# A change to a kernel

A Trainium2 kernel in raw Bass. Each change is traced through the code before it is run; then its result is given, and at the end why.

## The inputs

From the reference program:

~~~python
D_MODEL = 1024
BATCH = 1
SEQ = 1024
DEPTH = 2
EPS_RMS = 1e-6
EPS_LN = 1e-5
CONV_K = 4
CHUNK = 128
SSD_HEADS = 16
SSD_HEAD_DIM = 64
D_SSD = SSD_HEADS * SSD_HEAD_DIM
SSD_GROUPS = 2
SSD_STATE = 64
XBC = D_SSD + 2 * SSD_GROUPS * SSD_STATE
SGU_GROUPS = 8
SGU_CH = 128
D_SGU = SGU_GROUPS * SGU_CH
IN_COLS = D_SSD + XBC + SSD_HEADS + 2 * D_SGU
MIX_OUT = D_SSD + D_SGU
LRU_WIDTH = D_MODEL
LRU_HEADS = 8
LRU_BW = LRU_WIDTH // LRU_HEADS
LRU_C = 8.0
MOE_GROUPS = 4
EXPERTS_PER_GROUP = 8
N_EXPERTS = MOE_GROUPS * EXPERTS_PER_GROUP
TOP_K = 2
D_EXPERT = 512
DISPATCH_BLOCK = 128
N_EVEN = (DEPTH + 1) // 2
N_ODD = DEPTH // 2
kernel_name = "hybrid_ssd_sgu_rglru_hmoe"
~~~

The reference program's inputs, by name, type and shape:

~~~text
x: float32 [1, 1024, 1024]
norm_mix: float32 [2, 1024]
norm_ffn: float32 [2, 1024]
norm_final: float32 [1024]
ev_w_in: float32 [1, 1024, 4368]
ev_conv_w: float32 [1, 4, 1280]
ev_conv_b: float32 [1, 1280]
ev_dt_bias: float32 [1, 16]
ev_a_log: float32 [1, 16]
ev_d_skip: float32 [1, 16]
ev_ssd_norm: float32 [1, 1024]
ev_ln_v_g: float32 [1, 1024]
ev_ln_v_b: float32 [1, 1024]
ev_spatial_w: float32 [1, 8, 128, 128]
ev_spatial_b: float32 [1, 8, 128]
ev_w_out: float32 [1, 2048, 1024]
od_w_in: float32 [1, 1024, 2048]
od_conv_w: float32 [1, 4, 1024]
od_conv_b: float32 [1, 1024]
od_w_a: float32 [1, 8, 128, 128]
od_b_a: float32 [1, 1024]
od_w_i: float32 [1, 8, 128, 128]
od_b_i: float32 [1, 1024]
od_lam: float32 [1, 1024]
od_w_out: float32 [1, 1024, 1024]
moe_w_group: float32 [2, 1024, 4]
moe_b_group: float32 [2, 4]
moe_w_expert: float32 [2, 1024, 32]
moe_b_expert: float32 [2, 32]
moe_w1: float32 [2, 32, 1024, 512]
moe_w3: float32 [2, 32, 1024, 512]
moe_w2: float32 [2, 32, 512, 1024]
~~~

## The kernel

This version passes the check below. Parts that the changes do not touch are left out, as marked.

~~~python
from contextlib import ExitStack
import numpy as np
import concourse.bass as bass
from concourse import mybir
F32 = mybir.dt.float32
F32R = mybir.dt.float32r
BF16 = mybir.dt.bfloat16
I32 = mybir.dt.int32
U32 = mybir.dt.uint32
ALU = mybir.AluOpType
ACT = mybir.ActivationFunctionType
AX = mybir.AxisListType.X
P = 128
T = 1024
D = 1024
MT = T // P
KD = D // P
H = 16
# ... lines 19 to 25 left out
NE, EG, GE = 32, 4, 8
F = 512
LRU_C = 8.0
BLK = 128
OVF = (2 * T) // BLK - 1
# ... lines 31 to 43 left out
S_V, S_U, S_Z, S_X2, S_X0, S_A, S_B, S_I, S_O = 0, 2, 4, 6, 7, 9, 11, 13, 17
N_SL0 = 13
CV_CW, CV_CB, CV_SB = 0, 40, 50
CV_OW, CV_OB, CV_BA, CV_BI, CV_LAM, CV_N = 58, 90, 98, 106, 114, 122
NORM_MIX0, LN_G, LN_B, SSD_NORM, NORM_FFN0, NORM_MIX1, NORM_FFN1, NORM_FINAL = range(8)
class Chain:
    def __init__(self, eng, sem):
        self.eng, self.sem, self.n = eng, sem, 0
    def add(self, ins):
        self.n += 1
        ins.then_inc(self.sem, 1)
    def wait(self):
        self.eng.wait_ge(self.sem, self.n)
    def step(self, ins):
        self.add(ins)
        self.wait()
def trunk(nc, A, out):
    with ExitStack() as ctx:
# ... lines 62 to 68 left out
        def at(name, shape, dtype, offset):
            return nc.alloc_sbuf_tensor_at(name, shape, dtype, offset=offset)
        def sem(name):
            return ctx.enter_context(nc.semaphore(name))
# ... lines 73 to 77 left out
        ATH = at("act_t_hi", [P, KD, T], F32R, r_at)
        ATL = at("act_t_lo", [P, KD, T], F32R, r_at + 32768)
        WRAW = at("w_raw", [P, 2, 4, 512], F32, r_raw)
# ... lines 81 to 86 stand in the diff
        XTH = at("moe_xt_hi", [P, KD, P], F32R, r_v + 16384)
        XTL = at("moe_xt_lo", [P, KD, P], F32R, r_v + 20480)
        GTH = at("moe_gt_hi", [P, 4, P], F32R, r_v + 24576)
# ... lines 90 to 92 left out
        CX = [at(f"comb_x{i}", [P, D], F32, r_v + 4096 * i) for i in range(4)]
        CY = [at(f"comb_y{i}", [P, D], F32, r_v + 16384 + 4096 * i) for i in range(4)]
        XD = at("ssd_xd", [P, H, HP], F32, r_whi)
        XDD = at("ssd_xdd", [P, H, HP], F32, r_whi + 4096)
# ... lines 97 to 99 left out
        ZS = [at(f"ssd_z{i}", [P, D], F32, r_wlo + 4096 * i) for i in range(2)]
        YT = at("ssd_t", [P, H, HP], F32, r_wlo + 8192)
        YS = at("ssd_y", [P, H, HP], F32, r_wlo + 12288)
# ... lines 103 to 112 left out
        COLV = small("colvecs", [P, CV_N])
        HROW = small("head_rows", [P, 3, H])
# ... lines 115 to 122 left out
        VPOS = small("ovf_pos", [P, MT, 2])
# ... lines 124 to 135 left out
        XTILE = [scratch("norm", f"x{i}", [P, D]) for i in range(2)]
        HTILE = [scratch("norm", f"h{i}", [P, D]) for i in range(2)]
# ... lines 138 to 141 left out
        WSPT = scratch("uz", "spatial_t", [P, NG, P])
        BCT = [scratch("ssd", n, [P, T]) for n in ("bt", "ct")]
        DT = scratch("ssd", "dt", [P, MT, H])
# ... lines 145 to 151 stand in the diff
        ECL = at("ssd_ecl", [P, MT, H], F32, o_c + 1536)
        ECL2 = at("ssd_ecl2", [P, MT, 8], F32, o_c + 2048)
        NCL = at("ssd_ncl", [P, MT, H], F32, o_c + 2560)
        RES = [scratch("moe", f"res{i}", [P, 512]) for i in range(2)]
        HM = [scratch("moe", f"h{i}", [P, D]) for i in range(2)]
# ... lines 157 to 172 left out
        BK = scratch("route", "bk", [P, MT, 2])
# ... lines 174 to 187 left out
        HN = [scratch("comb", f"h{i}", [P, D]) for i in range(2)]
        OHB = at("ovf_onehot", [P, 2 * MT, P], F32, r_v)
        OXG = at("ovf_xg", [P, D], F32, r_v + 8192)
# ... lines 191 to 194 left out
        OY = at("ovf_y", [P, D], F32, r_v + 22528)
        OIDX = at("ovf_idx", [P, 1], I32, r_v + 26624)
        PS = ctx.enter_context(nc.psum_tensor("psum", [P, 8, 512], F32))
        ZD = nc.dram_tensor("scratch_z", [T, D], F32).ap()
        YG = nc.dram_tensor("scratch_ysgu", [T, D], F32).ap()
        XM = nc.dram_tensor("scratch_xmid", [T, D], F32).ap()
        X2 = nc.dram_tensor("scratch_x2", [T, D], F32).ap()
        HD = nc.dram_tensor("scratch_h", [T, D], F32).ap()
        YB = nc.dram_tensor("scratch_yb", [YROWS, D], F32).ap()
        phase_s = sem("phase_finished")
# ... lines 205 to 211 stand in the diff
        n_sq, n_ms, n_rstd, n_h = sem("norm_sq"), sem("norm_ms"), sem("norm_rstd"), sem("norm_h")
        n_tr, n_hi, n_lo = sem("tile_turned"), sem("turned_hi"), sem("turned_lo")
        x_in = [sem("x_in0"), sem("x_in1")]
        tile_st = [sem("tile_stored0"), sem("tile_stored1")]
        z_st = [sem("z_stored0"), sem("z_stored1")]
        z_in = [sem("z_in0"), sem("z_in1")]
        res_in = [sem("residual_in0"), sem("residual_in1")]
        a_tok, d_tok, p_tok, g_tok = sem("act_step"), sem("dve_step"), sem("pe_step"), sem("pool_step")
        h_st, xm_st = [sem("h_stored0"), sem("h_stored1")], sem("xmid_stored")
        zero_st = sem("zeros_stored")
        r_mm, r_log = sem("router_products"), sem("router_logits")
        m_hi, m_lo, m_unit = sem("moe_hi"), sem("moe_lo"), sem("moe_unit_used")
        m_xtr, m_xhi, m_xlo = sem("moe_x_turned"), sem("moe_x_hi"), sem("moe_x_lo")
        m_silu, m_gmul, m_gtr = sem("moe_silu"), sem("moe_gated"), sem("moe_g_turned")
        m_ghi, m_glo, m_yev = sem("moe_g_hi"), sem("moe_g_lo"), sem("moe_y_out_of_psum")
        y_st = [sem("y_stored0"), sem("y_stored1")]
        xg_in = [sem("xg_in0"), sem("xg_in1")]
        cur_set, gather_go = sem("cur_idx_set"), sem("gather_go")
        o_raw, o_xg, o_yst, o_v, o_a, o_p = ([sem(f"ovf_{n}{i}") for i in range(2)]
                                             for n in ("w_in", "x_in", "y_stored", "dve", "act", "pe"))
        cx_in = [sem(f"comb_x_in{i}") for i in range(4)]
        cy_in = [sem(f"comb_y_in{i}") for i in range(4)]
        c_add = sem("comb_added")
        x2_st = [sem(f"x2_stored{i}") for i in range(4)]
        out_st = [sem(f"out_stored{i}") for i in range(2)]
        l_w = [sem(f"lru_w_in{i}") for i in range(4)]
        l_a, l_v, l_p = sem("lru_act"), sem("lru_tile"), sem("lru_gates")
        l_hi, l_lo, l_taps = sem("lru_hi"), sem("lru_lo"), sem("lru_sp")
        block = ctx.enter_context(nc.Block())
        dve_chain = Chain(nc.vector, dve_ch)
        def finished(eng, k):
            eng.drain().then_inc(phase_s, 1)
            eng.wait_ge(phase_s, 4 * k)
# ... lines 245 to 249 left out
        U_V, U_U, U_Z, U_X, U_A, U_I, U_O = 0, 16, 32, 48, 59, 91, 107
# ... lines 251 to 254 left out
        def dve_mean(dve, q):
            dve.wait_ge(n_sq, sq_index(q))
            nc.vector.tensor_scalar(MS[:, q:q + 1], SS[:, q:q + 1], 1.0 / D, EPS_RMS, ALU.mult, ALU.add).then_inc(n_ms, 1)
# ... lines 258 to 298 left out
        def act_split(act, s):
            w = SLICES[s][3]
            for h in range(2):
                act.wait_ge(raw_in[h], mixer_raw(s))
                if s >= 2:
                    act.wait_ge(pass_done, s - 1)
                nc.scalar.activation(WHI[:, 2 * (s % 2) + h, :, 0:w], WRAW[:, h, :, 0:w], ACT.Copy).then_inc(w_hi_done, 1)
        def dve_split(dve, s):
            w = SLICES[s][3]
            for h in range(2):
                dve.wait_ge(w_hi_done, 2 * s + h + 1)
                slot = 2 * (s % 2) + h
                nc.vector.tensor_tensor(WLO[:, slot, :, 0:w], WRAW[:, h, :, 0:w], WHI[:, slot, :, 0:w].bitcast(F32),
                                        ALU.subtract).then_inc(w_lo_done, 1)
# ... lines 313 to 316 left out
        def pe_token_step(pe, s, m, u, u0):
            if m == 0:
                pe.wait_ge(w_lo_done, 2 * s + 2)
            if u - u0 >= 4:
                pe.wait_ge(step_use, u - 3)
# ... lines 322 to 329 left out
        def pe_chan_step(pe, s, j, u, u0):
            if j == 0:
                pe.wait_ge(w_lo_done, 2 * s + 2)
            if u - u0 >= 2:
                pe.wait_ge(step_use, u - 1)
# ... lines 335 to 346 left out
        def sp_phase0(sp):
            sp.dma_start(CONST[:], A["c_f32"]).then_inc(const_in, 16)
            sp.dma_start(GAM[0][:], A["norm_mix"][0:1, :].to_broadcast([P, D])).then_inc(gain_in[0], 16)
# ... lines 350 to 352 left out
            for r0, src in ((CV_CW, A["ev_conv_w"][0].rearrange("k (j p) -> (k j) p", p=P)),
# ... lines 354 to 360 left out
                sp.dma_start(V[r0:r0 + src.shape[0], 0, 0:P], src).then_inc(vec_in, 16)
            for i, n in enumerate(("ev_dt_bias", "ev_a_log", "ev_d_skip")):
                sp.dma_start(HROW[:, i, :], A[n].to_broadcast([P, H])).then_inc(vec_in, 16)
            for l in range(2):
                sp.dma_start(RB[:, l, 0:EG], A["moe_b_group"][l:l + 1, :].to_broadcast([P, EG])).then_inc(vec_in, 16)
                sp.dma_start(RB[:, l, EG:], A["moe_b_expert"][l:l + 1, :].to_broadcast([P, NE])).then_inc(vec_in, 16)
# ... lines 367 to 405 left out
        def pe_phase0(pe):
# ... lines 407 to 411 left out
            nc.tensor.transpose(PS[:, 5, 0:CV_N], V[0:CV_N, 0, 0:P], IDENT[0:CV_N, 0:CV_N]).then_inc(p_tok, 1)
        def sp_phase1(sp):
            sp.wait_ge(n_h, MT)
            sp.dma_start(GAM[0][:], A["ev_ln_v_b"].to_broadcast([P, D])).then_inc(gain_in[0], 16)
            sp.dma_start(GAM[1][:], A["ev_ln_v_g"].to_broadcast([P, D])).then_inc(gain_in[1], 16)
            sp.wait_ge(phase_s, 4)
# ... lines 418 to 420 left out
        def act_phase1(act):
            act_split(act, 1)
            for m in range(MT):
                act.wait_ge(step_mm, U_V + m + 1)
                nc.scalar.activation(V[:, m, 0:512], PS[:, m % 4, :], ACT.Gelu_apprx_tanh).then_inc(step_use, 1)
            act_split(act, 2)
            for m in range(MT):
                act.wait_ge(step_mm, U_V + 8 + m + 1)
                nc.scalar.activation(V[:, m, 512:1024], PS[:, m % 4, :], ACT.Gelu_apprx_tanh).then_inc(step_use, 1)
        def dve_phase1(dve):
            ch = dve_chain
            dve_split(dve, 1)
            for hb in range(2):
                dve.wait_ge(p_tok, 2 + hb)
                nc.vector.tensor_tensor(WSPT[:, 4 * hb:4 * hb + 4, :], PS[:, 4 + hb, :].rearrange("p (g t) -> p g t", g=4),
                                        UINC.unsqueeze(1).to_broadcast([P, 4, P]), ALU.mult).then_inc(d_tok, 1)
# ... lines 437 to 439 left out
            for m in range(MT):
                dve.wait_ge(step_use, U_V + 8 + m + 1)
# ... lines 442 to 449 left out
                nc.vector.tensor_tensor(V[:, m, :], V[:, m, :], GAM[0][:], ALU.add).then_inc(n_h, 1)
# ... lines 451 to 453 left out
        def dve_spatial(dve, m):
            for hb in range(2):
                dve.wait_ge(p_tok, 4 + 2 * m + hb)
                nc.vector.tensor_tensor(V[:, m, hb * 512:(hb + 1) * 512].rearrange("p (g d) -> p g d", g=4),
                                        PS[:, 4 + hb, :].rearrange("p (g d) -> p g d", g=4),
                                        COLV[:, CV_SB + 4 * hb:CV_SB + 4 * hb + 4].unsqueeze(2).to_broadcast([P, 4, P]),
                                        ALU.add).then_inc(d_tok, 1)
# ... lines 461 to 478 left out
        def pe_spatial(pe, m):
            pe.wait_ge(n_h, Q_LN + m + 1)
            for hb in range(2):
                pe.wait_ge(d_tok, 2 + 2 * (m - 1) + hb + 1 if m else 2)
# ... lines 483 to 486 left out
        def sp_phase2(sp):
            sp.wait_ge(n_h, Q_LN + MT)
            sp.dma_start(GAM[1][:], A["ev_ssd_norm"].to_broadcast([P, D])).then_inc(gain_in[1], 16)
            sp.dma_start(GAM[0][:], A["norm_ffn"][0:1, :].to_broadcast([P, D])).then_inc(gain_in[0], 16)
            for s in (3, 4):
                sp_slice(sp, s)
        def act_phase2(act):
            for n in range(2):
                act_split(act, S_U + n + 1)
                for m in range(MT):
                    u = U_U + 8 * n + m
                    act.wait_ge(step_mm, u + 1)
                    if 8 * n + m >= 2:
                        act.wait_ge(d_tok, D_U + 8 * n + m - 1)
                    nc.scalar.activation(UT[m % 2][:], PS[:, (8 * n + m) % 4, :], ACT.Gelu_apprx_tanh).then_inc(step_use, 1)
        D_U = 18
        def dve_phase2(dve):
            for n in range(2):
                dve_split(dve, S_U + n + 1)
                for m in range(MT):
                    u = U_U + 8 * n + m
                    dve.wait_ge(step_use, u + 1)
                    sl = V[:, m, n * 512:(n + 1) * 512]
                    nc.vector.tensor_tensor(sl, UT[m % 2][:], sl, ALU.mult).then_inc(d_tok, 1)
        def pool_phase2(pool):
            for n in range(2):
                for m in range(MT):
                    pool.wait_ge(d_tok, D_U + 8 * n + m + 1)
# ... lines 515 to 525 left out
        def act_phase3(act):
            for n in range(2):
                act_split(act, S_Z + n + 1)
                for m in range(MT):
# ... lines 530 to 533 left out
                    nc.scalar.activation(UT[m % 2][:], PS[:, j % 4, :], ACT.Silu).then_inc(step_use, 1)
# ... lines 535 to 537 left out
        def pool_phase3(pool):
            for j in range(16):
                n, m = divmod(j, 8)
                pool.wait_ge(step_use, U_Z + j + 1)
# ... lines 542 to 554 left out
        def act_phase4(act):
            act_split(act, 7)
            for j in range(11):
                if j == 3:
                    act_split(act, 8)
                if j == 7:
                    act_split(act, 9)
                if j == 2:
                    act_softplus(act)
                    continue
                t, i = CH_OF[j], j if j < 2 else j - 1
                acc = BCT[j] if j < 2 else CACC[j % 2]
                act.wait_ge(step_mm, U_X + j + 1)
                if j >= 5:
                    act.wait_ge(p_tok, P_X + 2 * (j - 4))
                nc.scalar.activation(acc[:], two_banks(2 * (j % 2)), ACT.Identity, bias=COLV[:, CV_CB + t:CV_CB + t + 1],
                                     scale=COLV[:, CV_CW + 30 + t:CV_CW + 31 + t]).then_inc(a_tok, 1)
                act.wait_ge(step_use, U_X + j + 1)
                nc.scalar.activation(acc[:], acc[:], ACT.Silu).then_inc(a_tok, 1)
        P_X = 19
        D_X = D_U + 16
        def a_count(j):
# ... lines 577 to 583 stand in the diff
            ch.step(nc.vector.reciprocal(z, z))
            ch.step(nc.vector.tensor_tensor(z, z, u, ALU.mult))
            ch.step(nc.vector.tensor_tensor(w, z, z, ALU.mult))
            ch.step(nc.vector.tensor_scalar(u, w, 2.0 / 15, 2.0 / 13, ALU.mult, ALU.add))
            for c in (11, 9, 7, 5, 3, 1):
                ch.step(nc.vector.tensor_tensor(u, u, w, ALU.mult))
                ch.step(nc.vector.tensor_scalar(u, u, 2.0 / c, None, ALU.add))
            ch.step(nc.vector.tensor_tensor(u, u, z, ALU.mult))
        def dve_phase4(dve):
            ch = dve_chain
            dve_split(dve, 7)
            for j in range(11):
                if j == 3:
                    dve_split(dve, 8)
                if j == 7:
# ... lines 599 to 616 stand in the diff
                src = two_banks(2 * (j % 2))
                for tap in (2, 1, 0):
                    sh = 3 - tap
# ... lines 620 to 624 left out
                    else:
                        ins.then_inc(step_use, 1)
# ... lines 627 to 629 left out
        def dve_xs(dve, j):
            for hb in range(2):
                dve.wait_ge(p_tok, P_X + 2 * (j - 3) + hb + 1)
                nc.vector.tensor_copy(V[:, 4 * hb:4 * hb + 4, (j - 3) * P:(j - 2) * P],
                                      PS[:, 4 + hb, :].rearrange("p (m c) -> p m c", m=4)).then_inc(d_tok, 1)
        def pe_phase4(pe):
            for j in range(2):
                pe_chan_step(pe, S_X2, j, U_X + j, U_X)
            pe.wait_ge(step_use, U_X + 1)
# ... lines 639 to 645 left out
            for j in range(3, 12):
# ... lines 647 to 651 left out
                if j >= 4:
                    i = j - 1
                    pe.wait_ge(a_tok, a_count(i))
                    for hb in range(2):
                        if i > 3:
                            pe.wait_ge(d_tok, D_X + 1 + 2 * (i - 4) + hb + 1)
# ... lines 658 to 664 left out
        def sp_phase5(sp):
            sp.wait_ge(phase_s, 4 * 5)
            for m in range(MT):
                if m >= 2:
                    sp.wait_ge(d_tok, D_S1 + DPC * (m - 2) + 12)
# ... lines 670 to 672 left out
        def pe_phase5(pe):
# ... lines 674 to 676 left out
            for m in range(MT):
                d0 = D_S1 + DPC * m
                t = slice(m * P, (m + 1) * P)
                pe.wait_ge(d_tok, d0)
# ... lines 681 to 694 left out
                def y_diag(q):
                    pe.wait_ge(d_tok, d0 + 5 + 2 * q)
# ... lines 697 to 722 left out
        def act_phase5(act):
            act.wait_ge(d_tok, D_S + 1)
            for t in (ECL, ECS):
                nc.scalar.activation(t[:], t[:], ACT.Exp)
            nc.scalar.activation(DEC[:], DEC[:], ACT.Exp).then_inc(a_tok, 1)
            for m in range(MT):
                d0 = D_S1 + DPC * m
                for q in range(4):
                    act.wait_ge(d_tok, d0 + 4 + 2 * q)
                    nc.scalar.activation(EX[q % 2][:], EX[q % 2][:], ACT.Exp).then_inc(a_tok, 1)
                if m:
                    act_turn_hi(act, T_SSD + m - 1, m - 1)
                act.wait_ge(d_tok, d0 + 12)
                act_square(Q_SSD + m, YS[:].rearrange("p h n -> p (h n)"), V[:, m, :])
            act_turn_hi(act, T_SSD + MT - 1, MT - 1)
        def dve_phase5(dve):
# ... lines 739 to 746 left out
            nc.vector.tensor_tensor(DEC[:], ECL[:], CSC[:], ALU.subtract).then_inc(d_tok, 1)
            dve.wait_ge(a_tok, A_S1)
            ch.step(nc.vector.tensor_copy(ECL2[0:64], ECL[0:64, :, 0:8]))
            nc.vector.tensor_copy(ECL2[64:128], ECL[64:128, :, 8:16]).then_inc(d_tok, 1)
            flat = lambda t: t[:].rearrange("p h n -> p (h n)")
            for m in range(MT):
                d0, p0, a0 = D_S1 + DPC * m, P_S1 + PPC * m, A_S1 + APC * m
                dve.wait_ge(d_tok, d0)
                xs = V[:, m, :].rearrange("p (h n) -> p h n", h=H)
                nc.vector.tensor_tensor(XD[:], xs, head_bc(DT, m, HP), ALU.mult).then_inc(d_tok, 1)
                dve.wait_ge(d_tok, d0 + 1)
                nc.vector.tensor_tensor(XDD[:], XD[:], head_bc(DEC, m, HP), ALU.mult).then_inc(d_tok, 1)
                dve.wait_ge(p_tok, p0 + 1)
                nc.vector.tensor_copy(BM[:], PS[:, 4, 256:256 + P]).then_inc(d_tok, 1)
# ... lines 761 to 763 left out
                for q in range(4):
                    e = EX[q % 2]
                    dve.wait_ge(p_tok, p0 + r_at[q])
                    nc.vector.tensor_tensor(e[:], PS[:, 6 + q % 2, :].rearrange("p (i t) -> p i t", i=4),
                                            CSC[:, m, 4 * q:4 * q + 4].unsqueeze(2).to_broadcast([P, 4, P]),
                                            ALU.subtract).then_inc(d_tok, 1)
                    dve.wait_ge(a_tok, a0 + q + 1)
                    nc.vector.tensor_tensor(e[:], e[:], PS[:, 4 + q // 2, 0:P].unsqueeze(1).to_broadcast([P, 4, P]),
                                            ALU.mult).then_inc(d_tok, 1)
# ... lines 773 to 782 left out
                nc.vector.tensor_tensor(flat(YS), flat(YS), ZS[m % 2][:], ALU.mult).then_inc(d_tok, 1)
# ... lines 784 to 856 left out
        def act_last_pass(act, layer, u):
            for m in range(MT + 1):
                if m < MT:
                    act.wait_ge(step_use, u + m + 1)
# ... lines 861 to 885 left out
        def pool_last_pass(pool, layer, u):
            for m in range(MT + 1):
                if m < MT:
                    pool_rstd(pool, Q_FFN[layer] + m)
                    pool.dma_start(rows(XM, m), V[:, m, :]).then_inc(xm_st, 16)
# ... lines 891 to 896 left out
        def dve_add_res(dve, layer, m, n, u, u0):
# ... lines 898 to 900 left out
            nc.vector.tensor_tensor(V[:, m, n * 512:(n + 1) * 512], PS[:, (u - u0) % 4, :], RES[m % 2][:],
                                    ALU.add).then_inc(step_use, 1)
# ... lines 903 to 910 left out
        def dve_phase6(dve):
# ... lines 912 to 918 left out
            def add(n, m):
# ... lines 920 to 922 left out
                nc.vector.tensor_tensor(sl, PS[:, (u - U_A) % 4, :], sl, ALU.add).then_inc(step_use, 1)
            dve_split(dve, 12)
            for m in range(MT):
                dve.wait_ge(step_use, U_A + 9 + m)
# ... lines 927 to 934 left out
        def act_route(act, layer):
            act.wait_ge(d_tok, D_R[layer] + 1)
            nc.scalar.activation(TMP[:], TMP[:], ACT.Exp)
            nc.scalar.activation(BK[:, :, 0:1], BK[:, :, 0:1], ACT.Exp).then_inc(a_tok, 1)
        def pe_route(pe, layer):
            pe.wait_ge(d_tok, D_R[layer] + 2)
# ... lines 941 to 956 left out
        def dve_route(dve, layer):
# ... lines 958 to 984 left out
            nc.vector.tensor_copy(EIF[:], EI[:, :, 0:2]).then_inc(d_tok, 1)
            dve.wait_ge(d_tok, d + 1)
# ... lines 987 to 990 left out
            nc.vector.tensor_tensor(MM[:], OH[:, 0], OH[:, 1], ALU.add).then_inc(d_tok, 1)
            for k in range(2):
                ch.add(nc.vector.tensor_tensor(OT[:, k], OH[:, k], TOKID.unsqueeze(2).to_broadcast([P, MT, NE]), ALU.mult))
            dve.wait_ge(a_tok, A_R[layer] + 1)
# ... lines 995 to 1010 left out
            ch.step(nc.vector.tensor_tensor(CMP[:], NOV[:, 0, :].unsqueeze(2).to_broadcast([P, NE, 7]),
                                            THRESH.unsqueeze(1).to_broadcast([P, NE, 7]), ALU.is_gt))
            ch.step(nc.vector.tensor_reduce(NOV[:, 1, :], CMP[:], AX, ALU.add))
            ch.step(nc.vector.tensor_tensor_scan(NOV[:, 2, :], ONES[:, 0:NE], NOV[:, 1, :], 0.0, ALU.mult, ALU.add))
            ch.step(nc.vector.tensor_tensor(CMS[:], NOV[:, 2, :].unsqueeze(1).to_broadcast([P, OVF, NE]),
                                            SLOTI.unsqueeze(2).to_broadcast([P, OVF, NE]), ALU.is_le))
            ch.step(nc.vector.tensor_reduce(ESL[:, 0:OVF], CMS[:], AX, ALU.add))
            ch.step(nc.vector.tensor_scalar(ESL[:, 0:OVF], ESL[:, 0:OVF], float(NE - 1), None, ALU.min))
            ch.step(nc.vector.tensor_copy(ESL[:, OVF:OVF + 1], NOV[:, 2, NE - 1:NE]))
            nc.vector.tensor_copy(REGS[:], ESL[:]).then_inc(d_tok, 1)
            ch.step(nc.vector.tensor_tensor(NOV[:, 0, :], NOV[:, 2, :], NOV[:, 1, :], ALU.subtract))
            ch.step(nc.vector.tensor_scalar(NOV[:, 0, :], NOV[:, 0, :], float(BLK), float((NE - 1) * BLK), ALU.mult, ALU.add))
            for k in range(2):
                ch.step(nc.vector.tensor_tensor(PR[:], OH[:, k], NOV[:, 0, :].unsqueeze(1).to_broadcast([P, MT, NE]), ALU.mult))
                ch.step(nc.vector.tensor_reduce(BK[:, :, k:k + 1], PR[:], AX, ALU.add))
            ch.step(nc.vector.tensor_scalar(EIF[:], EIF[:], float(BLK), None, ALU.mult))
            ch.step(nc.vector.tensor_tensor(BK[:], BK[:], EIF[:], ALU.subtract))
            ch.step(nc.vector.tensor_scalar(VPOS[:], POSK[:], float(BLK), None, ALU.is_ge))
            ch.step(nc.vector.tensor_tensor(BK[:], BK[:], VPOS[:], ALU.mult))
# ... lines 1030 to 1036 stand in the diff
        def unit(i, par, j):
            if isinstance(i, int) and 2 * i + par == 0:
                return j, j, 0
            if isinstance(i, int) and i == HALF:
                n = UNITS - 2 + j
# ... lines 1042 to 1049 left out
        def sp_moe_loads(sp, layer, i, par, j0, j1):
            e = i * 2 + par
            for j in range(j0, j1):
                n, slot, _ = unit(i, par, j)
                if not isinstance(n, int) or n >= 12:
                    sp.wait_ge(m_lo, n + (UNITS * layer - 11))
# ... lines 1056 to 1062 left out
        def sp_moe_store(sp, layer, i, par):
            f = i * 2 + par
            sp.wait_ge(m_yev, f * 2 + (2 * NE * layer + 2))
            sp.dma_start(YB[bass.ds(f * BLK, BLK), :], YSB[par][:]).then_inc(y_st[par], 16)
# ... lines 1067 to 1073 left out
        def sp_moe(sp, layer):
            if layer == 0:
                sp.wait_ge(n_h, Q_SSD + MT)
                sp.dma_start(GAM[1][:], A["norm_mix"][1:2, :].to_broadcast([P, D])).then_inc(gain_in[1], 16)
# ... lines 1078 to 1089 left out
        def pe_moe(pe, layer):
            c1, c2, cu = NE * layer, 2 * NE * layer, UNITS * layer
            def unit_products(i, par, j, o, lh, ll, k0, first, last):
                pe.wait_ge(m_lo, unit(i, par, j)[0] + (cu + 1))
# ... lines 1094 to 1174 left out
            def step(i, par):
                e = 2 * i + par if isinstance(i, int) else NE
                hi(i, par, 0)
                hi(i, par, 1)
                x_hi(i, par)
                hi(i, par, 2)
                hi(i, par, 3)
                if e >= 1:
                    g_hi(i, par)
                if e >= 2:
                    y_out(i, par, 4)
                if e >= 1:
                    hi(i, par, 4)
                    hi(i, par, 5)
                silu(i, par)
# ... lines 1190 to 1201 left out
        def dve_moe(dve, layer):
            c1, c2, cu = NE * layer, 2 * NE * layer, UNITS * layer
            def lo(i, par, j):
# ... lines 1205 to 1207 left out
                nc.vector.tensor_tensor(WLO[:, q], MRAW[slot][:], WHI[:, q].bitcast(F32), ALU.subtract).then_inc(m_lo, 1)
# ... lines 1209 to 1224 left out
            def step(i, par):
                e = 2 * i + par if isinstance(i, int) else NE
                lo(i, par, 0)
                lo(i, par, 1)
                if e >= 1:
                    gate(i, par)
                x_lo(i, par)
                lo(i, par, 2)
                lo(i, par, 3)
                if e >= 1:
                    g_lo(i, par)
                    lo(i, par, 4)
                    lo(i, par, 5)
# ... lines 1238 to 1246 left out
        def pool_moe(pool, layer):
            c2 = 2 * NE * layer
            def gather(i, par):
# ... lines 1250 to 1252 left out
                pool.wait_ge(d_tok, D_R[layer] + 4)
# ... lines 1254 to 1261 left out
            with pool.Fori(1, HALF) as i:
                gather(i, 0)
                gather(i, 1)
        OV_B, OP_B = OV_R + 2 * MT, OP_R + 2 * MT - 1
# ... lines 1266 to 1277 stand in the diff
                sp.wait_ge(o_p[layer], s * 5 + OP_B)
                e = sp.value_load(REGS[0:1, bass.ds(s, 1)], min_val=0, max_val=NE - 1)
                for i, name in enumerate(("moe_w1", "moe_w3")):
                    w = A[name][layer][bass.ds(e, 1)].rearrange("o (h c p) n -> (o h) p c n", p=P, c=4)
                    for h in range(2):
                        sp.dma_start(O_UNITS[2 * i + h][:], w[h]).then_inc(o_raw[layer], 16)
                w = A["moe_w2"][layer][bass.ds(e, 1)].rearrange("o (c p) (h n) -> (o h) p c n", p=P, n=512)
                for h in range(2):
                    sp.dma_start(O_UNITS[4 + h][:], w[h]).then_inc(o_raw[layer], 16)
                sp.wait_ge(o_v[layer], s * 6 + (OV_B + 6))
                sp.dma_start(YB[bass.ds((s + NE) * BLK, BLK), :], OY[:]).then_inc(o_yst[layer], 16)
            ovf_loop(sp, body)
        def pool_ovf(pool, layer):
            def body(s):
                pool.wait_ge(o_v[layer], s * 6 + (OV_B + 2))
                pool.sem_inc(gather_go, 1)
                pool.indirect_dma_start(out=OXG[:], out_offset=None, in_=HD[:, :],
                                        in_offset=bass.IndirectOffsetOnAxis(ap=OIDX[:, 0:1], axis=0)).then_inc(o_xg[layer], 16)
                pool.wait_ge(o_yst[layer], s * 16 + 16)
            ovf_loop(pool, body)
        def pe_ovf(pe, layer):
            def body(s):
                ov = s * 6 + OV_B
                pe.wait_ge(o_v[layer], ov + 1)
                for i in range(2 * MT):
                    mm = nc.tensor.matmul(PS[:, 2, 0:1], OHB[:, i, :], TOKID[:, i // 2:i // 2 + 1], start=(i == 0),
                                          stop=(i == 2 * MT - 1))
                mm.then_inc(o_p[layer], 1)
                pe.wait_ge(o_xg[layer], s * 16 + 16)
                for k in range(KD):
                    mm = nc.tensor.transpose(PS[:, 5 + k // 4, k % 4 * P:(k % 4 + 1) * P], OXG[:, k * P:(k + 1) * P], IDENT)
                mm.then_inc(o_p[layer], 1)
                pe.wait_ge(o_v[layer], ov + 3)
                pe.wait_ge(o_raw[layer], s * 96 + 96)
                for i in range(2):
                    for k in range(KD):
                        mm = nc.tensor.matmul(PS[:, i, :], OXT[:, k, :], O_UNITS[2 * i + k // 4][:, k % 4, :], start=(k == 0),
                                              stop=(k == KD - 1))
                mm.then_inc(o_p[layer], 1)
                pe.wait_ge(o_v[layer], ov + 4)
                for c in range(4):
                    mm = nc.tensor.transpose(PS[:, 2, c * P:(c + 1) * P], OGAT[:, c * P:(c + 1) * P], IDENT)
                mm.then_inc(o_p[layer], 1)
                pe.wait_ge(o_v[layer], ov + 5)
                for h in range(2):
                    for c in range(4):
                        mm = nc.tensor.matmul(PS[:, 3 + h, :], OGT[:, c, :], O_UNITS[4 + h][:, c, :], start=(c == 0), stop=(c == 3))
                mm.then_inc(o_p[layer], 1)
            ovf_loop(pe, body)
        def act_ovf(act, layer):
            def body(s):
                act.wait_ge(o_p[layer], s * 5 + (OP_B + 3))
                nc.scalar.activation(OSIL[:], PS[:, 0, :], ACT.Silu).then_inc(o_a[layer], 1)
            ovf_loop(act, body)
# ... lines 1332 to 1338 stand in the diff
                dve.wait_ge(o_p[layer], op + 1)
                nc.vector.tensor_copy(OIDX[:], PS[:, 2, 0:1]).then_inc(o_v[layer], 1)
                dve.wait_ge(o_p[layer], op + 2)
                nc.vector.tensor_copy(OXT[:].rearrange("p k t -> p (k t)"), two_banks(5)).then_inc(o_v[layer], 1)
                dve.wait_ge(o_a[layer], s + 1)
                nc.vector.tensor_tensor(OGAT[:], OSIL[:], PS[:, 1, :], ALU.mult).then_inc(o_v[layer], 1)
                dve.wait_ge(o_p[layer], op + 4)
                nc.vector.tensor_copy(OGT[:].rearrange("p c t -> p (c t)"), PS[:, 2, :]).then_inc(o_v[layer], 1)
# ... lines 1347 to 1354 stand in the diff
            for m in range(MT + 2):
                if m < MT:
                    if m >= 4:
# ... lines 1358 to 1384 left out
        def dve_combine(dve, layer):
            q0 = Q_NEXT[layer]
            dve.wait_ge(gain_in[1], 48 + 16 * layer)
            def scale(m):
# ... lines 1389 to 1435 left out
        def sp_phase11(sp):
            sp_slice(sp, 14)
            sp.wait_ge(phase_s, 4 * 11)
# ... lines 1439 to 1451 left out
        def pe_phase11(pe):
            for j in range(2 * KD + 1):
# ... lines 1454 to 1458 left out
                if j >= KD + 1:
                    t = j - KD - 1
                    pe.wait_ge(l_w[t % 4], 32 * (t // 4 + 1))
                    pe.wait_ge(step_use, U_I + KD + t + 1)
# ... lines 1463 to 1467 left out
                                                  start=True, stop=True)
                        mm.then_inc(l_p, 1)
        def act_phase11(act):
# ... lines 1471 to 1477 stand in the diff
                    nc.scalar.activation(V[:, j, :], two_banks(2 * (j % 2)), ACT.Gelu_apprx_tanh).then_inc(step_use, 1)
                    continue
                if j < 2 * KD:
# ... lines 1481 to 1484 left out
                    nc.scalar.activation(XRC[t % 2][:], two_banks(2 * (j % 2)), ACT.Identity,
                                         bias=COLV[:, CV_OB + t:CV_OB + t + 1],
                                         scale=COLV[:, CV_OW + 24 + t:CV_OW + 25 + t]).then_inc(l_a, 1)
                if j > KD:
                    act_lru(act, j - KD - 1)
        def act_lru(act, t):
# ... lines 1491 to 1500 left out
            nc.scalar.activation(th, a, ACT.Tanh, scale=LSP[:, 2, t:t + 1]).then_inc(l_a, 1)
            nc.scalar.activation(a, a, ACT.Exp, scale=LSP[:, 3, t:t + 1]).then_inc(l_a, 1)
            act.wait_ge(l_a, lru_n(t, 3))
            nc.scalar.activation(th, th, ACT.Sqrt).then_inc(l_a, 1)
        def dve_phase11(dve):
# ... lines 1506 to 1508 left out
            dve_split(dve, S_I + 1)
            dve.wait_ge(l_taps, 2)
            log1p_of(ch, LSP[:, 1, :], LSP[:, 2, :], LSP[:, 3, :])
            ch.step(nc.vector.tensor_scalar(LSP[:, 0, :], lam, -1.0, 0.0, ALU.mult, ALU.max))
            ch.step(nc.vector.tensor_tensor(LSP[:, 0, :], LSP[:, 0, :], LSP[:, 1, :], ALU.add))
# ... lines 1514 to 1520 stand in the diff
                    dve.wait_ge(l_a, ident_n(t))
                    src, acc = two_banks(2 * (j % 2)), XRC[t % 2]
                    for tap in (2, 1, 0):
# ... lines 1524 to 1529 left out
                        else:
                            ins.then_inc(step_use, 1)
                if j > KD:
# ... lines 1533 to 1535 left out
                    dve.wait_ge(step_use, U_I + KD + t + 1)
# ... lines 1537 to 1541 left out
                    nc.vector.tensor_tensor(V[:, t, :], th, V[:, t, :], ALU.mult).then_inc(l_v, 1)
        def sp_phase12(sp):
            sp.wait_ge(phase_s, 4 * 12)
            sp.dma_start(GAM[0][:], A["norm_ffn"][1:2, :].to_broadcast([P, D])).then_inc(gain_in[0], 16)
            for n in range(2):
                sp_residual(sp, 1, n)
        def pe_phase12(pe):
            pe.wait_ge(l_lo, KD)
            for m in range(MT):
                pe_token_step(pe, S_O, m, U_O + m, U_O)
            pe_pass_end(S_O)
            pe_last_pass(pe, 1, S_O + 1, U_O + 8, U_O)
# ... lines 1554 to 1569 stand in the diff
            pool_last_pass(pool, 1, U_O + 8)
        @block.sync
        def _(sp):
# ... lines 1573 to 1579 left out
            for layer in range(2):
                if layer:
                    sp_phase11(sp)
                    sp_phase12(sp)
# ... lines 1584 to 1590 stand in the diff
                sp.wait_ge(phase_s, 4 * (10 + 6 * layer))
                sp_combine(sp, layer)
        @block.scalar
# ... lines 1594 to 1740 left out
~~~

## The check

Each version is built for the chip and then run in the instruction-level simulator with its race detector on. The run must end, and the outputs must be finite and agree with the reference within bounds. A version can fail by a data race, a semaphore race, a deadlock, NaN or inf, wrong values, a read of memory that it has not written, or a refusal by the build. The simulator fills memory that was never written with NaN and refuses most reads of bytes that still belong to an earlier tile.

## Change 1, to the kernel above

~~~diff
--- before.py
+++ after.py
@@ -81,6 +81,7 @@
         WHI = at("w_hi", [P, 4, 4, 512], F32R, r_whi)
         WLO = at("w_lo", [P, 4, 4, 512], F32R, r_wlo)
         V = at("wide", [P, MT, D], F32, r_v)
+        SP1, SP2 = (V[:, i, D - P:] for i in range(2))
         MRAW = [at(f"moe_raw{i}", [P, 4, 512], F32,
                    r_raw + 8192 * i if i < 2 else r_at + 8192 * (i - 2) if i < 10 else r_v + 8192 * (i - 10))
                 for i in range(12)]
@@ -145,7 +146,6 @@
         ADT = scratch("ssd", "adt", [P, MT, H])
         CACC = [scratch("ssd", f"conv{i}", [P, T]) for i in range(2)]
         o_c = plans["ssd"] - 8192 + r_s
-        SP1, SP2 = (at(f"dt_sp{i}", [P, MT * H], F32, o_c + 512 * i) for i in range(2))
         CSC = at("ssd_cs", [P, MT, H], F32, o_c)
         DEC = at("ssd_dec", [P, MT, H], F32, o_c + 512)
         ECS = at("ssd_ecs", [P, MT, H], F32, o_c + 1024)
@@ -205,7 +205,7 @@
         const_in, vec_in, wsp_in, wr_in = sem("const_in"), sem("vectors_in"), sem("spatial_w_in"), sem("router_w_in")
         gain_in = [sem("gain_in0"), sem("gain_in1")]
         dve_ch, act_ch, pool_ch = sem("dve_chain"), sem("act_chain"), sem("pool_chain")
-        dve_loop = sem("dve_loop")
+        dve_loop = [sem("ovf_pos_set0"), sem("ovf_pos_set1")]
         raw_in = [sem(f"raw_in{i}") for i in range(12)]
         w_hi_done, w_lo_done, pass_done = sem("w_hi_done"), sem("w_lo_done"), sem("pass_done")
         step_mm, step_use = sem("step_products"), sem("step_consumed")
@@ -577,7 +577,7 @@
             return A_X + 2 * (j + 1) if j < 2 else A_X + 6 + 2 * (j - 2)
         def act_softplus(act):
             act.wait_ge(d_tok, D_X + 1)
-            nc.scalar.activation(SP2[:], SP1[:], ACT.Exp, scale=-1.0).then_inc(a_tok, 1)
+            nc.scalar.activation(SP2, SP1, ACT.Exp, scale=-1.0).then_inc(a_tok, 1)
             nc.scalar.activation(HROW[:, 1, :], HROW[:, 1, :], ACT.Exp).then_inc(a_tok, 1)
         def log1p_of(ch, u, z, w):
             ch.step(nc.vector.tensor_scalar(z, u, 2.0, None, ALU.add))
@@ -599,18 +599,20 @@
                     dve_split(dve, 9)
                 if j == 2:
                     dve.wait_ge(step_mm, U_X + 3)
-                    ch.step(nc.vector.tensor_tensor(DT[:], PS[:, 0, 0:MT * H].rearrange("p (m h) -> p m h", m=MT),
-                                                    HROW[:, 0, :].unsqueeze(1).to_broadcast([P, MT, H]), ALU.add))
+                    nc.vector.tensor_tensor(DT[:], PS[:, 0, 0:MT * H].rearrange("p (m h) -> p m h", m=MT),
+                                            HROW[:, 0, :].unsqueeze(1).to_broadcast([P, MT, H]), ALU.add).then_inc(step_use, 1)
+                    dve.wait_ge(step_use, U_X + 3)
                     dt = DT[:].rearrange("p m h -> p (m h)")
-                    nc.vector.scalar_tensor_tensor(out=SP1[:], in0=dt, scalar=-1.0, in1=dt, op0=ALU.mult, op1=ALU.max).then_inc(d_tok, 1)
+                    nc.vector.scalar_tensor_tensor(out=SP1, in0=dt, scalar=-1.0, in1=dt, op0=ALU.mult, op1=ALU.max).then_inc(d_tok, 1)
+                    continue
+                if j == 6:
                     dve.wait_ge(a_tok, a_count(1) + 2)
-                    log1p_of(ch, SP2[:], SP1[:], ADT[:].rearrange("p m h -> p (m h)"))
+                    log1p_of(ch, SP2, SP1, ADT[:].rearrange("p m h -> p (m h)"))
                     ch.step(nc.vector.tensor_scalar(dt, dt, 0.0, None, ALU.max))
-                    ch.step(nc.vector.tensor_tensor(dt, dt, SP2[:], ALU.add))
+                    ch.step(nc.vector.tensor_tensor(dt, dt, SP2, ALU.add))
                     ch.step(nc.vector.tensor_scalar(HROW[:, 1, :], HROW[:, 1, :], -1.0, None, ALU.mult))
-                    nc.vector.tensor_tensor(ADT[:], DT[:], HROW[:, 1, :].unsqueeze(1).to_broadcast([P, MT, H]),
-                                            ALU.mult).then_inc(step_use, 1)
-                    continue
+                    ch.step(nc.vector.tensor_tensor(ADT[:], DT[:], HROW[:, 1, :].unsqueeze(1).to_broadcast([P, MT, H]),
+                                                    ALU.mult))
                 t = CH_OF[j]
                 acc = BCT[j] if j < 2 else CACC[j % 2]
                 dve.wait_ge(a_tok, a_count(j) - 1)
@@ -1030,7 +1032,7 @@
             ch.step(nc.vector.tensor_tensor(BK[:], BK[:], EIF[:], ALU.add))
             ch.step(nc.vector.tensor_tensor(BK[:], BK[:], POSK[:], ALU.add))
             ch.step(nc.vector.tensor_copy(ROWI[:], BK[:]))
-            nc.vector.tensor_scalar(VPOS[:], BK[:], -float(NE * BLK), None, ALU.add).then_inc(dve_loop, 1)
+            nc.vector.tensor_scalar(VPOS[:], BK[:], -float(NE * BLK), None, ALU.add).then_inc(dve_loop[layer], 1)
             dve.wait_ge(p_tok, P_R[layer] + 2)
             nc.vector.tensor_copy(IDXA[:], PS[:, 2, 0:NE]).then_inc(d_tok, 1)
         UNITS, HALF = 6 * NE, NE // 2
@@ -1266,12 +1268,18 @@
         O_UNITS = [MRAW[2 + i] for i in range(6)]
         def ovf_loop(eng, body, each=None):
             n = eng.value_load(REGS[0:1, OVF:OVF + 1], min_val=0, max_val=OVF)
-            with eng.Fori(0, OVF) as s:
-                with eng.If(n > s):
-                    body(s)
+            with eng.If(n > 0):
+                body(0)
                 if each:
-                    each(s)
+                    each(0)
+                with eng.If(n > 1):
+                    with eng.Fori(1, OVF) as s:
+                        with eng.If(n > s):
+                            body(s)
+                        if each:
+                            each(s)
         def sp_ovf(sp, layer):
+            sp.wait_ge(m_lo, UNITS * (layer + 1))
             if layer == 0:
                 sp.wait_ge(zero_st, 16 * OVF)
             def body(s):
@@ -1332,7 +1340,7 @@
         def dve_ovf(dve, layer):
             def body(s):
                 op = s * 5 + OP_B
-                dve.wait_ge(dve_loop, s + ((OVF + 1) * layer + 1))
+                dve.wait_ge(dve_loop[layer], s + 1)
                 nc.vector.tensor_tensor(OHB[:], IOTA.unsqueeze(1).to_broadcast([P, 2 * MT, P]),
                                         VPOS[:].rearrange("p m k -> p (m k)").unsqueeze(2).to_broadcast([P, 2 * MT, P]),
                                         ALU.is_equal).then_inc(o_v[layer], 1)
@@ -1347,8 +1355,8 @@
                 dve.wait_ge(o_p[layer], op + 5)
                 nc.vector.tensor_copy(OY[:], two_banks(3)).then_inc(o_v[layer], 1)
             def each(s):
-                dve.wait_ge(dve_loop, s + ((OVF + 1) * layer + 1))
-                nc.vector.tensor_scalar(VPOS[:], VPOS[:], -float(BLK), None, ALU.add).then_inc(dve_loop, 1)
+                dve.wait_ge(dve_loop[layer], s + 1)
+                nc.vector.tensor_scalar(VPOS[:], VPOS[:], -float(BLK), None, ALU.add).then_inc(dve_loop[layer], 1)
             ovf_loop(dve, body, each)
         Q_NEXT = (Q_MIX1, Q_FIN)
         def sp_combine(sp, layer):
@@ -1471,7 +1479,7 @@
             act.wait_ge(l_taps, 1)
             nc.scalar.activation(LSP[:, 1, :], LSP[:, 0, :], ACT.Exp, scale=-1.0).then_inc(l_taps, 1)
             for j in range(2 * KD + 1):
-                if j in (0, 4, 8):
+                if j in (0, 4, 8, 12):
                     act_split(act, S_I + 1 + j // 4)
                 if j < KD:
                     act.wait_ge(step_mm, U_I + j + 1)
@@ -1514,7 +1522,7 @@
             ch.step(nc.vector.tensor_scalar(LSP[:, 2, :], LSP[:, 0, :], LRU_C / 2, None, ALU.mult))
             nc.vector.tensor_scalar(LSP[:, 3, :], LSP[:, 0, :], -LRU_C, None, ALU.mult).then_inc(l_taps, 1)
             for j in range(2 * KD + 1):
-                if j in (4, 8):
+                if j in (4, 8, 12):
                     dve_split(dve, S_I + 1 + j // 4)
                 if KD <= j < 2 * KD:
                     t = j - KD
@@ -1554,16 +1562,15 @@
         def act_phase12(act):
             for k in range(KD):
                 nc.scalar.activation(ATH[:, k, :], V[:, k, :], ACT.Copy).then_inc(l_hi, 1)
-            act_split(act, S_O)
             act_split(act, S_O + 1)
             act_last_pass(act, 1, U_O + 8)
         def dve_phase12(dve):
             for k in range(KD):
                 dve.wait_ge(l_hi, k + 1)
                 nc.vector.tensor_tensor(ATL[:, k, :], V[:, k, :], ATH[:, k, :].bitcast(F32), ALU.subtract).then_inc(l_lo, 1)
-            dve_split(dve, S_O)
-            dve_split(dve, S_O + 1)
-            for m in range(MT):
+            for m in range(MT):
+                if m == 1:
+                    dve_split(dve, S_O + 1)
                 dve_add_res(dve, 1, m, 0, U_O + m, U_O)
             dve_last_pass(dve, 1, U_O + 8, lambda m: dve_add_res(dve, 1, m, 1, U_O + 8 + m, U_O))
         def pool_phase12(pool):
@@ -1584,7 +1591,6 @@
                 sp_moe_prefetch(sp, layer)
                 sp.wait_ge(phase_s, 4 * (8 + 6 * layer))
                 sp_moe(sp, layer)
-                sp.wait_ge(phase_s, 4 * (9 + 6 * layer))
                 sp_ovf(sp, layer)
                 if layer == 0:
                     sp_slice(sp, S_I)
~~~

### Trace

1. Hunks in order.
- `SP1, SP2` move from `o_c` and `o_c + 512` to `V[:, 0, 896:1024]` and `V[:, 1, 896:1024]`; the old definition goes.
- `dve_loop` becomes a list of two, one per layer.
- `act_softplus` drops `[:]`.
- `dve_phase4`: at j=2 only DT and SP1 are produced, with `step_use` on DT; log1p, DT and ADT move to j=6.
- `dve_route`, `dve_ovf`: `dve_loop[layer]`, bases without the layer term.
- `ovf_loop`: trip 0 peeled under `If(n > 0)`, the rest under `If(n > 1)`.
- `sp_ovf`: gains `wait_ge(m_lo, UNITS * (layer + 1))`; the SP block loses its `phase_s` 9 + 6·layer wait.
- Phase 11, ACT and DVE: a split at j=12.
- Phase 12: `act_split(S_O)` and `dve_split(S_O)` removed, `dve_split(S_O + 1)` moved to m=1.

2. SP1/SP2 shapes and lifetime. D−P = 896, so each is [128, 128] F32, equal to MT*H = 8·16 and to `dt`. `act_softplus` takes them as APs; both SBUF, legal on ACT and DVE. Who else writes those bytes in phase 4? `dve_xs` writes columns `(j-3)*P:(j-2)*P`: j=3 gives 0:128, j=6 gives 384:512, j=10 gives 896:1024. Only j=10 touches them, on the same DVE queue, after the j=6 block whose every operation is a `ch.step` with a wait. The old place had to go: `o_c` is 8192 bytes before the plan's end, which by the two 4096-byte `CACC` tiles looks like `CACC[0]`, written from j=4.

3. Who read V before? Phase 2 writes V on DVE and Pool follows with `pool.wait_ge(d_tok, D_U + 8 * n + m + 1)`; the action lines are left out. If they are stores of V, is their completion ordered before SP1's write? `dve_xs` overwrites all of V in this phase and itself waits only on `p_tok`, so a phase-boundary order would cover SP1 as well. A wait placed in the left-out lines after j=2 would not. This stays a residue, with no printed line to make it a fault.

4. Order at j=2. DT's add now increments `step_use`; j=0 and j=1 have taken it to 49 and 50, and this makes 51 = U_X+3. `dve.wait_ge(step_use, U_X + 3)` follows, so the next read of `dt` is completed data. Could another engine meet that wait? ACT in phase 4 increments `a_tok`, PE `step_mm` and `p_tok`; `step_use` there is DVE's. PE's bank 0 is released at DT's read, the only PSUM read of that step. No early release.

5. ACT at j=2 waits `d_tok` D_X+1 = 35, the SP1 write, then writes SP2 and HROW with two `a_tok` increments. DVE at j=6 waits `a_count(1) + 2`, which is A_X+6: both done. `log1p_of` then overwrites SP1 (z), after ACT's read, and ADT (w), which is its own scratch. `dt` is a Python name set at j=2 and still bound at j=6. The final ADT product is a `ch.step`, so it lands before DVE moves on; ADT's users shown belong to phase 5. The branch for j=6 falls through to the normal taps, as it must, since j=6 is a convolution channel. Does the delay starve anyone? ACT and PE wait for later `step_use` values, and PE for later `d_tok` values, which arrive. Closed.

6. `dve_loop`. Names in step 1 cover all printed uses. Layer 0: route gives 1; trip 0 waits 1, `each(0)` gives 2; s=1 waits 2; s=14 waits 15 and leaves 16 (OVF = 2048/128 − 1 = 15). Layer 1 begins at 0 on its own semaphore, so a skipped layer-0 loop leaves no missing counts. With the old single semaphore and the `(OVF + 1) * layer` base, skipping would have hung. One more semaphore: the printed lists come to somewhat over a hundred, against the 256 on the core that the Trainium skill's overview gives, of which some are reserved.

7. `ovf_loop` counts. n=0: every engine reads the same REGS word and skips all. n=1: trip 0 only. n=3: trip 0, then s=1, 2 run the body and s=3..14 only `each`. n=15: all. With s=0 as an int, `s * 5 + OP_B`, `bass.ds(s, 1)` and `(s + NE) * BLK` stay plain integers; before they were register expressions. All five engines call the same function, so `o_v` advances 6 and `o_p` 5 per executed trip everywhere. VPOS is decremented before s=1 exactly once. `each(0)` writes VPOS after OHB's read: the body has meanwhile waited on `o_p`, which follows `o_v`. Closed.

8. SP without the phase wait. What did it protect? SP in trip 0 writes `O_UNITS` = MRAW[2..7], bytes `r_at` to `r_at + 49152`. The last readers are DVE's `tensor_tensor(WLO..., MRAW[slot]...)`, which increments `m_lo`, and ACT's hi copy, needed before it because DVE reads WHI. Units per layer are 6·32 = 192; PE's base `cu + 1` and the reload wait `n + (UNITS * layer - 11)` agree with 192 increments a layer. Waiting 192 or 384 means every raw slot has been consumed, and DVE is strict FIFO per the Trainium skill's tensor-engine page. PE multiplies from WHI and WLO, not MRAW. SP itself has already issued all loads in `sp_moe`, so it does not wait on itself.

9. The rest of what followed that wait. REGS is written in the route phase, covered by the kept `phase_s` 4·(8 + 6·layer). The OY store waits `o_v` at OV_B+6, produced in DVE's own overflow code. OY rows start at NE·BLK, past the expert rows. For s≥1 SP's reload waits `o_p` s·5+OP_B, after PE's last product. On layer 0 `sp_slice(sp, S_I)` may now start sooner, into WRAW, which is MRAW[0..1] (16384 bytes at `r_raw`): also free by `m_lo` 192. `sp_combine` keeps its phase wait.

10. Phase 11 split at j=12. S_I = 13, so j = 0, 4, 8, 12 give slices 14, 15, 16 and 17 = S_O; DVE has 14 ahead of the loop and 15, 16, 17 within. `act_split(17)` waits `pass_done` 16, that is passes 0..15; slice 15 serves steps 8..11. Slots 2·(17%2) = 2, 3 are slice 15's, so WHI and WLO are free. DVE waits `w_hi_done` 35 and 36, which carries the pass order on to WLO.

11. Can j=12 deadlock? ACT needs `raw_in` for slice 17. `sp_phase12` holds no slice load, so it is issued earlier on SP; lines 1439 to 1451 are left out. Slice 17's raw space needs slice 16's lo, done at j=8. If SP loads LRU gate weights first, t=7 reuses slot 3 and needs gate 3, which PE reaches at j=12 after `step_use` U_I+KD+4, DVE's j=11 work. ACT's j=11 Identity and gate t=2 come before its j=12 block. PE's pass 15 needs step 9's use for step 11, and gates t=0 and t=1 stand before it on PE. No cycle shows.

12. Phase 12. PE's step m=0 waits w_lo_done 36, already given. DVE adds m=0, then splits slice 18: `w_hi_done` 38 needs ACT, raw slice 18 (after lo of 17) and `pass_done` 17, from phase 11's pass 16. None needs m≥1 adds. PE can run four steps ahead; then DVE returns to m=1. ACT's ATH copies still precede its split, so `l_lo` reaches KD. No wait turns back on itself.

13. Weighing. No counted fault on any hunk. The riskiest new accesses are SP's early loads into MRAW[2..7], closed by `sp.wait_ge(m_lo, UNITS * (layer + 1))`, and SP1 in V, closed against `dve_xs` by its column range. The residue is the unseen order of earlier reads of V and the place of slice 17 on SP. The forecast is a pass.

Verdict before the run: it passes the check (chance of passing: 80 in 100).

### Result

The version passed the check.

## Why change 1 passed

A near version deadlocked:

~~~text
DeadlockException: Deadlock detected!
simulate(): machine quiescent with 48 timeline(s) still parked — deadlock:
  core 0 I-12201: parked on SemWait { wait: SyncWait { sync_type: semaphore, id: 180, ant_name: Some("ovf_dve1"), wait_mode: sem_ge_imm, wait_value: Some(17), wait_reg: None }, receive_overhead_ns: 29 }
  core 0 I-2452: parked on SemWait { wait: SyncWait { sync_type: semaphore, id: 184, ant_name: Some("ovf_pe1"), wait_mode: sem_ge_imm, wait_value: Some(18), wait_reg: None }, receive_overhead_ns: 8 }
[cut]
~~~

From that version to this one:

~~~diff
--- before.py
+++ after.py
@@ -206,5 +206,5 @@
         gain_in = [sem("gain_in0"), sem("gain_in1")]
         dve_ch, act_ch, pool_ch = sem("dve_chain"), sem("act_chain"), sem("pool_chain")
-        dve_loop = sem("dve_loop")
+        dve_loop = [sem("ovf_pos_set0"), sem("ovf_pos_set1")]
         raw_in = [sem(f"raw_in{i}") for i in range(12)]
         w_hi_done, w_lo_done, pass_done = sem("w_hi_done"), sem("w_lo_done"), sem("pass_done")
@@ -1033,5 +1033,5 @@
             ch.step(nc.vector.tensor_tensor(BK[:], BK[:], POSK[:], ALU.add))
             ch.step(nc.vector.tensor_copy(ROWI[:], BK[:]))
-            nc.vector.tensor_scalar(VPOS[:], BK[:], -float(NE * BLK), None, ALU.add).then_inc(dve_loop, 1)
+            nc.vector.tensor_scalar(VPOS[:], BK[:], -float(NE * BLK), None, ALU.add).then_inc(dve_loop[layer], 1)
             dve.wait_ge(p_tok, P_R[layer] + 2)
             nc.vector.tensor_copy(IDXA[:], PS[:, 2, 0:NE]).then_inc(d_tok, 1)
@@ -1341,5 +1341,5 @@
             def body(s):
                 op = s * 5 + OP_B
-                dve.wait_ge(dve_loop, s + ((OVF + 1) * layer + 1))
+                dve.wait_ge(dve_loop[layer], s + 1)
                 nc.vector.tensor_tensor(OHB[:], IOTA.unsqueeze(1).to_broadcast([P, 2 * MT, P]),
                                         VPOS[:].rearrange("p m k -> p (m k)").unsqueeze(2).to_broadcast([P, 2 * MT, P]),
@@ -1356,6 +1356,6 @@
                 nc.vector.tensor_copy(OY[:], two_banks(3)).then_inc(o_v[layer], 1)
             def each(s):
-                dve.wait_ge(dve_loop, s + ((OVF + 1) * layer + 1))
-                nc.vector.tensor_scalar(VPOS[:], VPOS[:], -float(BLK), None, ALU.add).then_inc(dve_loop, 1)
+                dve.wait_ge(dve_loop[layer], s + 1)
+                nc.vector.tensor_scalar(VPOS[:], VPOS[:], -float(BLK), None, ALU.add).then_inc(dve_loop[layer], 1)
             ovf_loop(dve, body, each)
         Q_NEXT = (Q_MIX1, Q_FIN)
~~~

The change leaves the overflow loop early: `with eng.If(n > 0)` and `with eng.If(n > 1)` skip `each`, so the number of `dve_loop` increments now depends on the data. The place most easily broken is the next layer's start count.

The passing code keeps it right with one semaphore per layer: route increments `dve_loop[layer]` to 1, and trip s waits `dve_loop[layer]` for `s + 1`. The deciding rule is in the code: a base added up from earlier increments holds only if all of them happen.

The near version kept the shared semaphore and the base `(OVF + 1) * layer + 1`, with OVF = 15. Layer 1, s = 0 waits for 17. If layer 0 had n = 0, the count is 1, and 2 after layer 1's route; with n = 1 it is 3. Only n > 1 gives 16, then 17. The kernel before the change always ran `each` 15 times, which protected that base.

The message fits layer 1, trip 0: `ovf_dve1` at 17 is likely PE's `ov + 1`, waiting for OHB, and `ovf_pe1` at 18 likely ACT's `OP_B + 3`, if OV_R and OP_R, not printed, are 0. DVE's own wait is likely in the cut part.

The trace in hindsight. The forecast was right. Step 6 decided it: it counted layer 0 up to 16, started layer 1 afresh, and said that the shared semaphore would hang when layer 0 skips, which the near run bears out. It did not work out that n = 1 also falls short, at 3 against 17. Step 5's "ADT's users shown belong to phase 5" has no printed line behind it, since no printed line of phase 5 reads ADT. Step 3 rested on left-out Pool lines, step 11 on the left-out load order, and step 2 partly on an inferred place for `CACC`. The pass settles, for this run, the doubt over earlier reads of V and slice 17's load; how it fares on a chip is not run.

To carry over. When a loop that increments a semaphore becomes skippable, recount every later wait whose constant assumes all its trips, for the trip counts 0, 1 and more; a semaphore per layer with a base of its own removes the dependence.
